# A change to a kernel

A Trainium2 kernel in raw Bass. Each change is traced through the code before it is run; then its result is given, and at the end why.

## The inputs

From the reference program:

~~~python
D_MODEL = 1024
BATCH = 1
SEQ = 256
DEPTH = 1
N_MEM = 256
EPS = 1e-5
NEG = -1e30
BIG = 1e30
N_HEADS_A = 8
N_KV_A = 2
HG_A = N_HEADS_A // N_KV_A
DH_A = 64
CMP_BLOCK = 32
CMP_STRIDE = 16
SUB_PER_CMP = CMP_BLOCK // CMP_STRIDE
SLC_BLOCK = 64
SUB_PER_SLC = SLC_BLOCK // CMP_STRIDE
N_SEL = 16
WINDOW = 512
PHI_HIDDEN = 128
Q_BLOCK = 64
N_HEADS_B = 4
DH_B = 128
CONV_K = 4
CHUNK = 64
NSA_Q = N_HEADS_A * DH_A
NSA_KV = N_KV_A * DH_A
NSA_GATES = 3 * N_HEADS_A
M_INNER = N_HEADS_B * DH_B
IN_COLS = NSA_Q + 6 * NSA_KV + NSA_GATES + 2 * M_INNER + 2 * N_HEADS_B + 2 * D_MODEL
N_HEADS_X = 4
DH_X = D_MODEL // N_HEADS_X
N_EXPERTS = 32
TOP_K = 4
D_FF = D_MODEL
SWIGLU_LIMIT = 7.0
SWIGLU_ALPHA = 1.702
MOE_BLOCK = 256
kernel_name = 'hybrid_nsa_mlstm_moe_block'
~~~

The reference program's inputs, by name, type and shape:

~~~text
x: float32 [1, 256, 1024]
mem: float32 [1, 256, 1024]
g_mix: float32 [1, 1024]
w_in: float32 [1, 1024, 4384]
pe_cmp_k: float32 [1, 32, 64]
pe_cmp_v: float32 [1, 32, 64]
w_phi1_k: float32 [1, 2048, 128]
w_phi2_k: float32 [1, 128, 64]
w_phi1_v: float32 [1, 2048, 128]
w_phi2_v: float32 [1, 128, 64]
w_conv: float32 [1, 4, 512]
b_conv: float32 [1, 512]
w_q_m: float32 [1, 4, 128, 128]
w_k_m: float32 [1, 4, 128, 128]
w_v_m: float32 [1, 4, 128, 128]
b_i: float32 [1, 4]
b_f: float32 [1, 4]
mh_gain: float32 [1, 512]
skip_m: float32 [1, 512]
w_up_a: float32 [1, 512, 1024]
w_up_b: float32 [1, 512, 1024]
w_o_mix: float32 [1, 1024, 1024]
g_x: float32 [1, 1024]
g_mem: float32 [1, 1024]
w_q_x: float32 [1, 1024, 1024]
w_k_x: float32 [1, 1024, 1024]
w_v_x: float32 [1, 1024, 1024]
w_o_x: float32 [1, 1024, 1024]
g_ffn: float32 [1, 1024]
w_router: float32 [1, 1024, 32]
b_router: float32 [1, 32]
w_gu: float32 [1, 32, 1024, 2048]
b_gu: float32 [1, 32, 2048]
w_down: float32 [1, 32, 1024, 1024]
b_down: float32 [1, 32, 1024]
g_final: float32 [1024]
~~~

## The kernel

This version passes the check below. Parts that the changes do not touch are left out, as marked.

~~~python
from contextlib import ExitStack
import concourse.bass as bass
from concourse import mybir
F32 = mybir.dt.float32
I32 = mybir.dt.int32
ALU = mybir.AluOpType
ACT = mybir.ActivationFunctionType
AX = mybir.AxisListType
P = 128
T = 256
TT = T // P
D = 1024
C = D // P
EPS = 1e-5
NEG = -1e30
HA, DA = 8, 64
PAIRS = HA // 2
CMP_BLOCK, CMP_STRIDE = 32, 16
NCMP = T // CMP_STRIDE - 1
CW = 16
HM, DM = 4, 128
HX = 4
NE, TOPK = 32, 4
SLOTS = 64
MORE = T // SLOTS - 1
NBLK = NE + T * TOPK // SLOTS - 1
BCOL = 48
# ... lines 28 to 37 left out
SLOT_N = 6
SLOT_W = 4096
PIECES = ["q", "kcvs", "kwg", "xm", "phik", "phiv", "op", "ga0", "ga1", "gb0", "gb1",
          "kx0", "kx1", "vx0", "vx1", "ua", "ub", "om0", "om1", "qx0", "qx1", "ox0", "ox1"]
LAST_USE = {"q": "q1", "kcvs": "ksvs", "kwg": "if", "xm": "xm1", "phik": "cmpB", "phiv": "cmpB", "op": "op1",
            "ga0": "ga1", "ga1": "ga3", "gb0": "gb1", "gb1": "gb3", "kx0": "kx1", "kx1": "kx3", "vx0": "vx1",
            "vx1": "vx3", "ua": "ub3", "ub": "ub3", "om0": "om0_1", "om1": "om1_1", "qx0": "qx1", "qx1": "qx3",
# ... lines 45 to 51 stand in the diff
    return [f"{k}{n}" for k, n in FILL[2 * step:2 * step + 2]]
def group_order():
    g = ["gmix", "tm0", "tm1", "tm2", "tm3", "q0", "q1", "vec", "kcvc", "ksvs", "kwvw", "gn", "if", "xm0", "xm1",
# ... lines 55 to 81 left out
BANKS = 8
ROUTING = [("rt", 4), ("slot", 5), ("pos", 7), ("cnt", 6), ("rank", 7), ("meta", 6), ("blk", 7)]
def placed_groups():
    at, uses = {}, [0] * BANKS
    for name, b in [(name, i % BANKS) for i, name in enumerate(group_order())] + ROUTING:
        at[name] = (b, uses[b])
# ... lines 88 to 90 left out
YB = 0
GBK, UBK, XBK, ZBK = 4, 5, 6, 7
def program(nc, A, out):
    ctx = ExitStack()
    with ctx:
        def sb(name, shape, dt=F32):
            return ctx.enter_context(nc.sbuf_tensor(name, shape, dt))
        def sem(name):
            return ctx.enter_context(nc.semaphore(name))
# ... lines 100 to 115 stand in the diff
        r_p = r_tp[:, HM * T:2 * HM * T]
        r_dm = sb("r_dm", [P, 2 * 2 * T])
# ... lines 118 to 131 stand in the diff
        def small(n):
            small_at[0] += n
            assert small_at[0] <= 512
# ... lines 135 to 157 left out
        gain2 = small(C)
        x_tok = r_x[:].rearrange("p (t d) -> p t d", t=TT)
# ... lines 160 to 164 left out
        hT = r_hT.rearrange("p (c t) -> p c t", c=C)
        memT = r_memT[:].rearrange("p (c t) -> p c t", c=C)
        oxT = memT
# ... lines 168 to 184 stand in the diff
        conv = r_tmp.rearrange("p (h t) -> p h t", h=HM)
        hs = r_tmp.rearrange("p (t h e) -> p t h e", t=TT, h=HM)
# ... lines 187 to 193 stand in the diff
        junk = {"mix": r_hT, "mem": r_memT, "x": r_xs, "ffn": r_xs}
        lg = r_gb[:, 0:64].rearrange("p (t e) -> p t e", t=TT)
        lgm = r_gb[:, 64:128].rearrange("p (t e) -> p t e", t=TT)
        top = r_gb[:, 128:144].rearrange("p (t e) -> p t e", t=TT)
        mask = r_gb[:, 144:208].rearrange("p (t e) -> p t e", t=TT)
        gexp = r_gb[:, 208:272].rearrange("p (t e) -> p t e", t=TT)
        gate = r_gb[:, 272:336].rearrange("p (t e) -> p t e", t=TT)
# ... lines 201 to 207 stand in the diff
        sel3 = r_gb[0:NE, 880:880 + MORE * 16].rearrange("p (c b) -> p c b", c=MORE)
        rank = r_gb[0:NE, 928:928 + MORE]
        blksel4 = r_gb[:, 944:944 + BCOL]
        blksel = blksel4[0:NE]
        blkoff = r_gb[0:NE, 992:992 + BCOL]
        idx16 = r_gb[:, 1040:1056]
        strict = r_gb[:, 1056:1056 + T]
        mT = r_gb[0:NE, 1312:1568]
# ... lines 216 to 229 stand in the diff
        xg = r_memT[:].rearrange("p (b c s) -> p b c s", b=2, c=C)
        gact, uact, sig, hact = (r_ga[:, 512:1024], r_ga[:, 1024:1536], r_ga[:, 1536:2048], r_kx[:, 0:512])
        hactT = r_kx[:, 512:1024].rearrange("p (c n s) -> p c n s", c=4, n=2)
# ... lines 233 to 237 left out
        loaded = [sem(f"loaded{i}") for i in range(SLOT_N)]
        freed = [sem(f"freed{i}") for i in range(SLOT_N)]
        filled = [sem(f"filled{i}") for i in range(BANKS)]
        drained = [sem(f"drained{i}") for i in range(BANKS)]
        vrow_clear, vec_loaded, gmix_loaded = sem("vrow_clear"), sem("vec_loaded"), sem("gmix_loaded")
        x_loaded, mem_loaded = sem("x_loaded"), sem("mem_loaded")
        small_loaded, wm_loaded, x_again, wr_loaded = sem("small_loaded"), sem("wm_loaded"), sem("x_again"), sem("wr_loaded")
        late_loaded, gfin_loaded = sem("late_loaded"), sem("gfin_loaded")
        odd_loaded = [sem(f"odd_loaded{j}") for j in range(HEADS)]
        odd_freed = [sem(f"odd_freed{j}") for j in range(HEADS)]
        consts, p_chain = sem("consts"), sem("p_chain")
        v_chain, a_chain = sem("v_chain"), sem("a_chain")
        sq_done, msq_ready = sem("sq_done"), sem("msq_ready")
        std_ready, xs_ready = sem("std_ready"), sem("xs_ready")
        gate_e, blk_ready, gelu_in = sem("gate_e"), sem("blk_ready"), sem("gelu_in")
        gelu_e, gelu_done = sem("gelu_e"), sem("gelu_done")
        fabs_ready, softp_ready = sem("fabs_ready"), sem("softp_ready")
        rows_ready, em_done = sem("rows_ready"), sem("em_done")
        conv_ready, silu_e, xc_ready = sem("conv_ready"), sem("silu_e"), sem("xc_ready")
        cm_in, cm_e, cm_done = sem("cm_in"), sem("cm_e"), sem("cm_done")
        s_max, s_exp = sem("s_max"), sem("s_exp")
        s_fac, s_prob = sem("s_fac"), sem("s_prob")
        dm_e, var_ready, lstd_ready = sem("dm_e"), sem("var_ready"), sem("lstd_ready")
        hn_ready, merged_ready = sem("hn_ready"), sem("merged_ready")
        cx_max, cx_inv, cx_prob = sem("cx_max"), sem("cx_inv"), sem("cx_prob")
        r_top, r_exp, r_gate = sem("r_top"), sem("r_exp"), sem("r_gate")
        r_ovf, r_sel = sem("r_ovf"), sem("r_sel")
        place_ready, placeg_ready = sem("place_ready"), sem("placeg_ready")
        gathered, xg_ready = sem("gathered"), sem("xg_ready")
        g_limited, sig_done, h_ready = sem("g_limited"), sem("sig_done"), sem("h_ready")
        cur_ready, ht_done, hT_ready, g_chain = sem("cur_ready"), sem("ht_done"), sem("hT_ready"), sem("g_chain")
        pt_done, scat_ready = sem("pt_done"), sem("scat_ready")
        yslot_ready, scattered = sem("yslot_ready"), sem("scattered")
        fin_sq, fin_v, fin_std = sem("fin_sq"), sem("fin_v"), sem("fin_std")
        out_ready, out_sem = sem("out_ready"), sem("out_sem")
        slot_of, need = {}, {}
# ... lines 274 to 278 left out
        eslot = {name: (len(PIECES) + j) % SLOT_N for j, name in enumerate(EXPERT_PIECES)}
        def bank(name):
            return ps[:, AT[name][0], :]
# ... lines 282 to 284 left out
        def filled_of(eng, name):
            b, turn = AT[name]
            eng.wait_ge(filled[b], turn + 1)
# ... lines 288 to 294 left out
        gu_dram = A["w_gu"].rearrange("l e (j p k) n -> (l e) j p k n", k=2, p=P)
        dn_dram = A["w_down"].rearrange("l e (j p k) n -> (l e) j p k n", k=4, p=P)
        more = slice(NE, NE + 16)
        block = ctx.enter_context(nc.Block())
        @block.sync
        def _(sp):
            sp.dma_start(gmix, A["g_mix"][0].rearrange("(c p) -> c p", p=P)).then_inc(gmix_loaded, 16)
            x_dram = A["x"][0].rearrange("(t p) d -> p t d", p=P)
            for t in range(TT):
                sp.dma_start(x_tok[:, t], x_dram[:, t]).then_inc(x_loaded, 16)
            def piece(name):
# ... lines 306 to 336 left out
                for dst, src in pairs:
                    sp.dma_start(dst, src).then_inc(loaded[s], 16)
            piece("q")
            m_dram = A["mem"][0].rearrange("(t p) d -> p t d", p=P)
            for t in range(TT):
                sp.dma_start(mem_tok[:, t], m_dram[:, t]).then_inc(mem_loaded, 16)
            sp.wait_ge(vrow_clear, 1)
            for name, r, n in (("g_x", R_X, C), ("g_mem", R_MEM, C), ("g_ffn", R_FFN, C),
                               ("b_conv", R_BC, HM), ("mh_gain", R_GAIN, HM), ("skip_m", R_SKIP, HM)):
                sp.dma_start(vrow[r:r + n, :], A[name][0].rearrange("(c p) -> c p", p=P)).then_inc(vec_loaded, 16)
            sp.dma_start(vrow[R_WC:R_WC + 4 * HM, :], A["w_conv"][0].rearrange("r (c p) -> (r c) p", p=P))\
                .then_inc(vec_loaded, 16)
            for r, name in ((R_PEK, "pe_cmp_k"), (R_PEV, "pe_cmp_v")):
                for g in range(2):
                    sp.dma_start(vrow[r:r + CMP_BLOCK, g * DA:(g + 1) * DA], A[name][0]).then_inc(vec_loaded, 16)
            for name in ("kcvs", "kwg", "xm"):
                piece(name)
            sp.wait_ge(consts, 1)
            sp.dma_start(bif[0:HM, 0:1], A["b_i"][0].rearrange("(h a) -> h a", a=1)).then_inc(small_loaded, 16)
            sp.dma_start(bif[0:HM, 1:2], A["b_f"][0].rearrange("(h a) -> h a", a=1)).then_inc(small_loaded, 16)
            sp.dma_start(w2[:, 0], A["w_phi2_k"][0]).then_inc(small_loaded, 16)
            sp.dma_start(w2[:, 1], A["w_phi2_v"][0]).then_inc(small_loaded, 16)
            sp.dma_start(brow, A["b_router"].partition_broadcast(P)[:, 0]).then_inc(small_loaded, 16)
            for k, name in enumerate(("w_q_m", "w_k_m", "w_v_m")):
                sp.dma_start(wm[:, k], A[name][0].rearrange("h d e -> d h e")).then_inc(wm_loaded, 16)
            for name in PIECES[4:]:
                piece(name)
            def expert_piece(e, j):
# ... lines 365 to 370 left out
                sp.dma_start(dst, src).then_inc(loaded[s], 16)
            def first_block(part):
                for j in part:
                    filled_of(sp, LAST_USE[PIECES[len(PIECES) + j - SLOT_N]])
# ... lines 375 to 384 stand in the diff
                    expert_piece(p * 2, j)
            def others(i):
                for j in range(HEADS, 6):
                    sp.wait_ge(freed[eslot[EXPERT_PIECES[j]]], i)
# ... lines 389 to 398 stand in the diff
            first_block(range(4, 6))
            sp.wait_ge(sq_done, 8)
            odd_half(1, 2, 1)
            filled_of(sp, "rt")
# ... lines 403 to 414 left out
                even_heads(p + 1)
# ... lines 416 to 421 stand in the diff
                with sp.Fori(NE, nblk) as i:
                    e = sp.value_load(cnt_i[0:1, bass.ds(i - (NE - 1), 1)], min_val=0, max_val=NE - 1)
                    for j in range(6):
                        sp.wait_ge(freed[eslot[EXPERT_PIECES[j]]], i - NE // 2 if j < HEADS else i)
                        expert_piece(e, j)
            for t in range(TT):
                sp.wait_ge(out_ready, t + 1)
                sp.dma_start(out[0, t * P:(t + 1) * P], x_tok[:, t]).then_inc(out_sem, 16)
            sp.wait_ge(out_sem, 16 * TT)
        @block.gpsimd
        def _(pool):
            count = [0]
            def link(ins):
# ... lines 435 to 454 stand in the diff
                                   base=P * t - (CMP_BLOCK - 1), pattern=[[-CMP_STRIDE, CW]], channel_multiplier=1)
                last = pool.affine_select(out=mmaskc[:, t], in_=ones[:, 0:CW], compare_op=ALU.is_ge, fill=0.0,
# ... lines 457 to 474 stand in the diff
            link(pool.memset(blksel4, 0.0))
            pool.memset(blkoff, 0.0)
            for q in range(4):
                link(pool.affine_select(out=blksel4[:, 0:NE], in_=blksel4[:, 0:NE], compare_op=ALU.not_equal, fill=1.0,
# ... lines 479 to 487 stand in the diff
            def link(ins):
                count[0] += 1
                ins.then_inc(a_chain, 1)
                act.wait_ge(a_chain, count[0])
# ... lines 492 to 540 left out
            drained_of(act, "vec")
            gained("te0", memT, R_MEM, 0)
            gained("te2", memT, R_MEM, 2)
            copy("op0", so[:, 0], bank("op0"), ACT.Tanh, scale=0.5)
            act.wait_ge(gelu_in, 1)
# ... lines 546 to 552 stand in the diff
                kind, n = name[:2], int(name[2])
# ... lines 554 to 561 left out
            for h in range(HA + 1):
# ... lines 563 to 580 left out
                if h == 1:
                    for m in range(HM):
                        filled_of(act, f"mq{m}")
                        nc.scalar.activation(mqk[:, m, 0], bank(f"mq{m}")[:, 0:T], ACT.Copy)
                        nc.scalar.activation(mqk[:, m, 1], bank(f"mq{m}")[:, T:2 * T], ACT.Copy,
                                             scale=float(DM) ** -0.5).then_inc(drained[AT[f"mq{m}"][0]], 1)
# ... lines 587 to 594 left out
                    nc.scalar.activation(hst, lnm, ACT.Sqrt).then_inc(lstd_ready, 1)
# ... lines 596 to 606 stand in the diff
                act.wait_ge(cx_max, h + 1)
# ... lines 608 to 627 left out
            cross_scale(1)
# ... lines 629 to 637 stand in the diff
            for t in range(TT):
                last = nc.scalar.activation(gexp[:, t], lg[:, t], ACT.Exp, bias=negtop[:, t:t + 1])
            last.then_inc(r_exp, 1)
            def block_steps(i):
                act.wait_ge(g_limited, i + 1)
                nc.scalar.activation(sig, gact, ACT.Sigmoid, scale=1.702).then_inc(sig_done, 1)
                act.wait_ge(pt_done, i + 1)
                nc.scalar.activation(scat, ps[:, GBK, 0:T], ACT.Copy).then_inc(scat_ready, 1)
                act.wait_ge(freed[eslot["dn1"]], i + 1)
                nc.scalar.activation(y_slot, ps[:, ZBK, :], ACT.Copy).then_inc(yslot_ready, 1)
# ... lines 648 to 664 left out
        def _(pe):
            mm = nc.tensor.matmul
            def begin(name):
                b, turn = AT[name]
                if turn:
                    pe.wait_ge(drained[b], turn)
                return ps[:, b, :]
            def end(name, ins):
                ins.then_inc(filled[AT[name][0]], 1)
# ... lines 674 to 707 left out
            w = wslot("q", C, 512)
            for n in range(2):
# ... lines 710 to 716 stand in the diff
            feature_group("ksvs", [stationary(w, 2)], hT)
# ... lines 718 to 793 left out
            def filler(name):
                kind, n = name[:2], int(name[2])
                half = f"{kind}{n // 2}"
# ... lines 797 to 810 left out
            for h in range(HA + 1):
# ... lines 812 to 826 left out
                if h < HA:
                    c, half, g = h // 2, h % 2, h // PAIRS
# ... lines 829 to 911 left out
            drained_of(pe, "pv3")
# ... lines 913 to 985 left out
            pe.wait_ge(wr_loaded, 16)
# ... lines 987 to 990 left out
            for t in range(TT):
                for n in range(2):
                    b = YB + 2 * t + n
                    drained_of(pe, [name for name in AT if AT[name][0] == b][-1])
                    mm(ps[:, b, :], ident[:], x_tok[:, t, n * 512:(n + 1) * 512], start=True, stop=False,
                       skip_group_check=True)
# ... lines 997 to 1014 left out
            def scatter():
                for t in range(TT):
                    for n in range(2):
                        half = slice(n * SLOTS, (n + 1) * SLOTS)
# ... lines 1019 to 1021 left out
            def halves(bk, stationary_, moving, start, stop):
                for n in range(2):
                    last = mm(ps[n * SLOTS:(n + 1) * SLOTS, bk, :], stationary_, moving(n), start=start, stop=stop,
                              skip_group_check=True)
                return last
            def slots_by_expert():
# ... lines 1028 to 1030 left out
                for t in range(TT):
                    last = mm(o[0:NE, T + t * P:T + t * P + P], mask[:, t], ident[:], start=True, stop=True)
                end("pos", last)
# ... lines 1034 to 1040 stand in the diff
            def further_ranks():
                pe.wait_ge(r_ovf, 1)
                o = begin("rank")
                mm(o[0:NE, 0:MORE], strict[0:NE, 0:NE], ovf, start=True, stop=False)
                end("rank", mm(o[0:NE, 0:MORE], ones[0:NE, 0:NE], ovs, start=False, stop=True))
            def further_tables():
                pe.wait_ge(r_sel, 1)
                o = begin("meta")
                mm(o[0:1, 0:16], eidx[0:NE, 0:1], blksel[:, more], start=True, stop=True)
                end("meta", mm(o[0:1, 16:16 + MORE], ones[0:NE, 0:1], ovf, start=True, stop=True))
                o = begin("blk")
# ... lines 1052 to 1069 stand in the diff
                w = ring[:, s].rearrange("p (k n) -> p k n", k=2 if j < 4 else 4)
                return lambda k, a: w[:, k, a:a + 512]
# ... lines 1072 to 1077 left out
            def gate_up(xs_, i, heads_used, odd, after):
                for j in range(4):
# ... lines 1080 to 1084 left out
                    last.then_inc(odd_freed[j] if odd and j < HEADS else freed[eslot[EXPERT_PIECES[j]]], 1)
                    after(j)
            def turn_places():
                for t in range(TT):
                    last = nc.tensor.transpose(ps[:, GBK, t * P:(t + 1) * P], placeg[:, t], ident[:])
                last.then_inc(pt_done, 1)
            def turn_hidden():
# ... lines 1092 to 1104 stand in the diff
                    gates_and_counts()
# ... lines 1106 to 1113 left out
            def expert_block(i, pair, buf, odd, with_tables=False):
                pe.wait_ge(xg_ready, pair * 2 + 2)
# ... lines 1116 to 1126 left out
                if not (is_block(i, NE - 2) or is_block(i, NE - 1)):
                    pe.wait_ge(place_ready, pair + 2)
# ... lines 1129 to 1132 left out
                if not is_block(i, NE - 1):
                    pe.wait_ge(cur_ready, i + 2)
# ... lines 1135 to 1141 stand in the diff
                pe.wait_ge(cur_ready, i + 1)
# ... lines 1143 to 1147 left out
                turn_places()
# ... lines 1149 to 1155 stand in the diff
            def four_blocks(n, tables_in=None):
                for e in range(4):
                    expert_block(n * 4 + e, n * 2 + e // 2, e // 2, e % 2, e == tables_in)
# ... lines 1159 to 1162 left out
            drained_of(pe, "slot")
# ... lines 1164 to 1170 stand in the diff
            with pe.Fori(1, 6) as n:
# ... lines 1172 to 1182 left out
        def _(dve):
            count = [0]
            V = nc.vector
            def link(ins):
                count[0] += 1
                ins.then_inc(v_chain, 1)
                dve.wait_ge(v_chain, count[0])
# ... lines 1190 to 1209 left out
            drain("gmix", V.tensor_copy(vT[:, 0:C], bank("gmix")[:, 0:C]))
# ... lines 1211 to 1217 left out
            drain("vec", V.tensor_copy(vT[:, C:P], bank("vec")[:, C:P]))
            drained_of(dve, "vec")
# ... lines 1220 to 1290 left out
            drain("cmp2", V.tensor_copy(vc[0:NCMP], bank("cmp2")[0:NCMP, 2 * CW:2 * CW + P]
                                        .rearrange("p (g d) -> p g d", g=2)))
            for g in range(2):
                name = ("csA", "csB")[g]
                filled_of(dve, name)
                for t in range(TT):
                    s = bank(name)[:, t * PAIRS * CW:(t + 1) * PAIRS * CW].rearrange("p (c j) -> p c j", j=CW)
                    m = rmaskc[:, t, 0:NCMP].unsqueeze(1).broadcast_to([P, PAIRS, NCMP])
                    last = V.scalar_tensor_tensor(out=pcmp[:, t].rearrange("p (c e) j -> p c e j", e=2)[:, :, g, 0:NCMP],
                                                  in0=s[:, :, 0:NCMP], scalar=float(DA) ** -0.5, in1=m,
# ... lines 1301 to 1307 stand in the diff
                .then_inc(cm_in, 1)
            dve.wait_ge(cm_e, 1)
# ... lines 1310 to 1319 left out
            drain("mt", V.tensor_copy(cmcol, bank("mt")[:, 0:16].rearrange("p (k t h) -> p k t h", k=2, t=TT)))
# ... lines 1321 to 1327 stand in the diff
                    filled_of(dve, name)
                    drain(name, V.tensor_copy(vx[:, n % 2, (n // 2) * 512:(n // 2) * 512 + 512], bank(name)))
            for h in range(HA + 1):
# ... lines 1331 to 1353 left out
                if h == 1:
                    for t in range(TT):
                        filled_of(dve, f"mv{t}")
                        drain(f"mv{t}", V.tensor_copy(mv[:, t, :, 0:DM], bank(f"mv{t}").rearrange("p (h e) -> p h e", h=HM)))
# ... lines 1358 to 1373 left out
                if 2 <= h <= 5:
# ... lines 1375 to 1383 left out
                    name = f"ms{m}"
# ... lines 1385 to 1391 stand in the diff
                    for m in range(HM):
                        drained_of(dve, f"mn{m}")
                    link(V.tensor_scalar(hsum, hsum, 1.0 / DM, None, ALU.mult))
# ... lines 1395 to 1399 left out
                    V.tensor_scalar(lnm, lnm, 1.0 / DM, EPS, ALU.mult, ALU.add).then_inc(var_ready, 1)
# ... lines 1401 to 1443 left out
            dve.wait_ge(x_again, 16)
# ... lines 1445 to 1485 left out
            V.tensor_scalar(negtop.unsqueeze(2), top[:, :, 0:1], -1.0, None, ALU.mult).then_inc(r_top, 1)
# ... lines 1487 to 1514 left out
            def pick_expert(i):
                V.tensor_copy(cur, blksel4[:, bass.ds(i, 1)].broadcast_to([P, SLOTS])).then_inc(cur_ready, 1)
# ... lines 1517 to 1531 left out
            def further_blocks():
                filled_of(dve, "pos")
                link(V.tensor_copy(mT, bank("pos")[0:NE, T:2 * T]))
                link(V.scalar_tensor_tensor(out=posT, in0=bank("pos")[0:NE, 0:T], scalar=1024.0, in1=mT, op0=ALU.add,
# ... lines 1536 to 1542 stand in the diff
                    last = V.tensor_scalar(ovf[:, c:c + 1], cnt, float(SLOTS * (c + 1)), None, ALU.is_gt)
# ... lines 1544 to 1560 left out
                V.scalar_tensor_tensor(out=blkoff[:, more], in0=sel3[:, 2], scalar=-float(3 * SLOTS),
                                       in1=blkoff[:, more], op0=ALU.mult, op1=ALU.add).then_inc(r_sel, 1)
# ... lines 1563 to 1569 left out
                drain("blk", V.tensor_copy(gate_b[:, :, more], bank("blk")[:, 32:64].rearrange("p (t b) -> p t b", t=TT)))
            def places_with_gates(i):
                for t in range(TT):
# ... lines 1573 to 1580 stand in the diff
                dve.wait_ge(g_chain, i * 2 + 1)
                V.scalar_tensor_tensor(out=uact, in0=uact, scalar=1.0, in1=gact, op0=ALU.add, op1=ALU.mult)\
                    .then_inc(g_chain, 1)
                dve.wait_ge(g_chain, i * 2 + 2)
                dve.wait_ge(sig_done, i + 1)
                V.tensor_tensor(hact, uact, sig, ALU.mult).then_inc(h_ready, 1)
# ... lines 1587 to 1593 stand in the diff
                if not odd and not is_block(i, NE - 2):
# ... lines 1595 to 1601 stand in the diff
                    take_half(i + 2, XBK, 1 - buf, odd)
                hidden_turned(i)
            def late_steps(i):
                find_slots(i, 1)
# ... lines 1606 to 1620 stand in the diff
            with dve.Fori(1, 6) as n:
# ... lines 1622 to 1630 left out
            dve.wait_ge(gfin_loaded, 16)
# ... lines 1632 to 1639 left out
_INS = ["x", "mem", "g_mix", "w_in", "pe_cmp_k", "pe_cmp_v", "w_phi1_k", "w_phi2_k", "w_phi1_v", "w_phi2_v",
        "w_conv", "b_conv", "w_q_m", "w_k_m", "w_v_m", "b_i", "b_f", "mh_gain", "skip_m", "w_up_a", "w_up_b",
        "w_o_mix", "g_x", "g_mem", "w_q_x", "w_k_x", "w_v_x", "w_o_x", "g_ffn", "w_router", "b_router",
        "w_gu", "b_gu", "w_down", "b_down", "g_final"]
def kernel(**inputs):
    import numpy as _np
# ... lines 1646 to 1652 stand in the diff
        arrays[f"in_{name}_dram"] = a
# ... lines 1654 to 1658 left out
~~~

## The check

Each version is built for the chip and then run in the instruction-level simulator with its race detector on. The run must end, and the outputs must be finite and agree with the reference within bounds. A version can fail by a data race, a semaphore race, a deadlock, NaN or inf, wrong values, a read of memory that it has not written, or a refusal by the build. The simulator fills memory that was never written with NaN and refuses most reads of bytes that still belong to an earlier tile. The race detector takes semaphore waits and drains, with what follows from them, as order. Queue order serves between TensorE's matmuls and transposes, except in the row-tile case below; on another engine it does not order a compute instruction's write after an earlier compute instruction's read, whatever the distance. It also counts as data races, when nothing orders them, two engines on one PSUM bank and 32-partition quadrant, reads included; two matmuls from different row tiles of one tiling mode into one bank and quadrant; and two Pool instructions in which different Q7 cores both read or both write the same 16 partitions, the cores being counted from each operand's start partition. A wait on an engine's compute instruction covers its earlier compute instructions. Most reads of SBUF or PSUM bytes last written under another tensor's name are refused, padding included.

## Change 1, to the kernel above

~~~diff
--- before.py
+++ after.py
@@ -45,7 +45,7 @@
             "ox0": "ro0_1", "ox1": "ro1_1"}
 DMAS = {"kwg": 2, "phik": 2, "phiv": 2}
 EXPERT_PIECES = ["gu0", "gu1", "gu2", "gu3", "dn0", "dn1"]
-HEADS = 3
+HEADS = 5
 FILL = [("ga", n) for n in range(4)] + [("gb", n) for n in range(4)] + \
        [("kx", n) for n in range(4)] + [("vx", n) for n in range(4)]
 def filler_names(step):
@@ -100,16 +100,18 @@
         ps = ctx.enter_context(nc.psum_tensor("ps", [P, BANKS, 512], F32))
         ring = sb("ring", [P, SLOT_N, SLOT_W])
         r_x = sb("r_x", [P, TT * D])
-        r_odd = [sb(f"r_odd{j}", [P, SLOT_W]) for j in range(HEADS)]
+        r_odd = [sb(f"r_odd{j}", [P, SLOT_W]) for j in range(4)]
+        r_gbx = sb("r_gbx", [P, 1672 + SLOT_W])
+        r_odd.append(r_gbx[:, 1672:1672 + SLOT_W])
         r_at, r_mem = r_odd[0][:, 0:TT * D], r_odd[0][:, TT * D:SLOT_W]
         r_tp, r_hT = r_odd[1][:, 0:2 * HM * T], r_odd[1][:, 2 * HM * T:SLOT_W]
         r_xmc, r_xs = r_odd[2][:, 0:2 * HM * T], r_odd[2][:, 2 * HM * T:SLOT_W]
         r_memT = sb("r_memT", [P, C * T])
         r_kx = sb("r_kx", [P, C * T])
         r_ga = sb("r_ga", [P, C * T])
-        r_gb = sb("r_gb", [P, C * T])
-        r_q = sb("r_q", [P, PAIRS * T])
-        r_so = sb("r_so", [P, TT * 512])
+        r_gb = r_gbx[:, 0:C * T]
+        r_q = r_gbx[:, C * T:C * T + PAIRS * T]
+        r_so = r_gbx[:, C * T + PAIRS * T:C * T + PAIRS * T + TT * 512]
         r_xm = r_xmc[:, 0:HM * T]
         r_xc = r_xmc[:, HM * T:2 * HM * T]
         r_tmp = r_tp[:, 0:HM * T]
@@ -118,14 +120,19 @@
         kskw = r_at[:, 0:4 * T].rearrange("p (b g t) -> p b g t", b=2, g=2)
         vsvw = r_at[:, 4 * T:6 * T].rearrange("p (b t e) -> p b t e", b=2, t=TT)
         kcvc = r_at[:, 6 * T:8 * T].rearrange("p (b t) -> p b t", b=2)
-        mv = sb("mv", [P, TT, HM, DM + 4])
-        vrow = sb("vrow", [P, P])
+        early_at = [0]
+        def early(n):
+            early_at[0] += n
+            assert early_at[0] <= SLOT_W
+            return r_odd[3][:, early_at[0] - n:early_at[0]]
+        mv = early(TT * HM * (DM + 4)).rearrange("p (t h e) -> p t h e", t=TT, h=HM)
+        vrow = early(P)
         vT = sb("vT", [P, P])
-        w2 = sb("w2", [P, 2, DA])
+        w2 = early(2 * DA).rearrange("p (k d) -> p k d", k=2)
         ident = sb("ident", [P, P])
         ones = sb("ones", [P, T])
-        causal = sb("causal", [P, T])
-        upper = sb("upper", [P, P])
+        causal = early(T)
+        upper = early(P)
         sm = sb("sm", [P, 512])
         cnt_i = sb("cnt_i", [1, 32], I32)
         small_at = [0]
@@ -168,17 +175,17 @@
         kx = r_kx[:].rearrange("p (c t) -> p c t", c=C)
         wm = r_kx[:, 0:3 * HM * DM].rearrange("p (k h e) -> p k h e", k=3, h=HM)
         sga = r_ga[:].rearrange("p (c t) -> p c t", c=C)
-        sgb = r_gb[:].rearrange("p (c t) -> p c t", c=C)
+        sgb = r_gb.rearrange("p (c t) -> p c t", c=C)
         rows = r_gb[0:HM, :].rearrange("p (k t) -> p k t", k=8)
         qx = sgb
-        qT = r_q[:].rearrange("p (c t) -> p c t", c=PAIRS)
+        qT = r_q.rearrange("p (c t) -> p c t", c=PAIRS)
         yaT = qT
         pr = r_p.rearrange("p (t b k) -> p t b k", t=2, b=2)
-        pcmp = sb("pcmp", [P, TT, HA, CW])
+        pcmp = early(TT * HA * CW).rearrange("p (t h j) -> p t h j", t=TT, h=HA)
         vc = kcvc[:, 0, 0:P].rearrange("p (g d) -> p g d", g=2)
         mrow = kcvc[0:HM, 1]
         gmix = kcvc[0:C, 0, 0:P]
-        so = r_so[:].rearrange("p (t d) -> p t d", t=TT)
+        so = r_so.rearrange("p (t d) -> p t d", t=TT)
         xm = r_xm.rearrange("p (h t) -> p h t", h=HM)
         ybT = xm
         xc = r_xc.rearrange("p (h t) -> p h t", h=HM)
@@ -187,7 +194,7 @@
         blocks = r_dm[:, 0:2 * CMP_BLOCK * NCMP].rearrange("p (k s j) -> p k s j", k=2, s=CMP_BLOCK)
         dm = r_dm[:].rearrange("p (b s t) -> p b s t", b=2, s=2)
         px = [r_p.rearrange("p (t m) -> p t m", t=4), r_tmp.rearrange("p (t m) -> p t m", t=4)]
-        wr = r_q[:, 512:512 + C * NE].rearrange("p (c e) -> p c e", c=C)
+        wr = r_kx[:, 1536:1536 + C * NE].rearrange("p (c e) -> p c e", c=C)
         hid_rows, hidT, hid2 = r_p[:, 0:P], r_p[:, P:2 * P], r_p[:, 2 * P:3 * P]
         gelT = r_p[:, 3 * P:4 * P].rearrange("p (g k j) -> p g k j", g=2, k=2)
         pxT = r_dm[:].rearrange("p (b m t) -> p b m t", b=2, m=2)
@@ -201,7 +208,7 @@
         gsum = r_gb[:, 336:340]
         negtop = r_gb[:, 340:342]
         posT = r_gb[0:NE, 352:608]
-        gateT = r_gb[0:NE, 608:864]
+        gateT4 = r_gb[:, 608:864]
         cnt = r_gb[0:NE, 864:865]
         ovf = r_gb[0:NE, 868:868 + MORE]
         ovs = r_gb[0:NE, 872:872 + MORE]
@@ -216,14 +223,14 @@
         metas = r_gb[0:1, 1568:1568 + 32]
         eidx = r_gb[:, 1600:1602]
         lge = r_gb[:, 1608:1672].rearrange("p (t e) -> p t e", t=TT)
-        pos_b = r_q[:, 0:TT * BCOL].rearrange("p (t b) -> p t b", t=TT)
-        gate_b = r_q[:, TT * BCOL:2 * TT * BCOL].rearrange("p (t b) -> p t b", t=TT)
-        iota_s = r_q[:, 256:256 + 2 * SLOTS]
-        cur = r_q[:, 400:400 + SLOTS]
+        pos_b = r_kx[:, 1536:1536 + TT * BCOL].rearrange("p (t b) -> p t b", t=TT)
+        gate_b = r_kx[:, 1536 + TT * BCOL:1536 + 2 * TT * BCOL].rearrange("p (t b) -> p t b", t=TT)
+        iota_s = r_kx[:, 1792:1792 + 2 * SLOTS]
+        cur = r_kx[:, 1920:1920 + SLOTS]
         bgu_rows = r_ga[:, 0:512]
-        bdn_rows = r_so[0:NE, :]
+        bdn_rows = r_dm[:, 768:1024]
         gfin = r_xmc[:, 0:D]
-        odd_slot = [r.rearrange("p (k n) -> p k n", k=2) for r in r_odd]
+        odd_slot = [r_odd[j].rearrange("p (k n) -> p k n", k=2 if j < 4 else 4) for j in range(HEADS)]
         x_rows = r_x[:].rearrange("p (t j q k) -> p t j k q", t=TT, j=4, k=2)
         gain_ffn = gain2.unsqueeze(2).broadcast_to([P, C, SLOTS])
         gain_half = [gain2[:, 4 * q:4 * q + 4].unsqueeze(2).broadcast_to([P, 4, 2 * SLOTS]) for q in range(2)]
@@ -375,10 +382,12 @@
                     expert_piece(0, j)
             def odd_half(e, j, k):
                 sp.dma_start(odd_slot[j][:, k], gu_dram[e, j][:, k]).then_inc(odd_loaded[j], 16)
+            def odd_piece(e, j):
+                sp.dma_start(odd_slot[j], gu_dram[e, j] if j < 4 else dn_dram[e, j - 4]).then_inc(odd_loaded[j], 16)
             def odd_heads(p):
                 for j in range(HEADS):
                     sp.wait_ge(odd_freed[j], p)
-                    sp.dma_start(odd_slot[j], gu_dram[p * 2 + 1, j]).then_inc(odd_loaded[j], 16)
+                    odd_piece(p * 2 + 1, j)
             def even_heads(p):
                 for j in range(HEADS):
                     sp.wait_ge(freed[eslot[EXPERT_PIECES[j]]], p)
@@ -389,10 +398,13 @@
                     expert_piece(i, j)
             first_block(range(2))
             filled_of(sp, "pv3")
+            odd_piece(1, 3)
             odd_half(1, 0, 0)
             filled_of(sp, "ub3")
             odd_half(1, 2, 0)
             first_block(range(2, 4))
+            filled_of(sp, "sx3")
+            odd_piece(1, 4)
             filled_of(sp, "ox3")
             odd_half(1, 0, 1)
             odd_half(1, 1, 0)
@@ -416,6 +428,9 @@
             others(NE - 2)
             odd_heads(NE // 2 - 1)
             others(NE - 1)
+            sp.wait_ge(odd_freed[2], NE // 2)
+            sp.dma_start(gfin, A["g_final"].rearrange("(a d) -> a d", a=1).partition_broadcast(P))\
+                .then_inc(gfin_loaded, 16)
             drained_of(sp, "meta")
             nblk = sp.value_load(cnt_i[0:1, 0:1], min_val=NE, max_val=NBLK)
             with sp.If(nblk > NE):
@@ -435,20 +450,20 @@
                 count[0] += 1
                 ins.then_inc(p_chain, 1)
                 pool.wait_ge(p_chain, count[0])
-            pool.memset(vrow[:], 0.0).then_inc(vrow_clear, 1)
+            pool.memset(vrow, 0.0).then_inc(vrow_clear, 1)
             pool.memset(hid_rows, 0.0)
             link(pool.memset(ident[:], 0.0))
             pool.memset(ones[:], 1.0)
             pool.memset(sm[:], 0.0)
             pool.memset(cnt_i[:], 0)
-            pool.memset(mv[:], 1.0)
-            pool.memset(pcmp[:], 0.0)
-            pool.memset(causal[:], 0.0)
+            pool.memset(mv, 1.0)
+            pool.memset(pcmp, 0.0)
+            pool.memset(causal, 0.0)
             link(pool.affine_select(out=ident[:], in_=ident[:], compare_op=ALU.not_equal, fill=1.0, base=0,
                                     pattern=[[-1, P]], channel_multiplier=1))
             pool.affine_select(out=causal[:, P:T], in_=causal[:, P:T], compare_op=ALU.is_ge, fill=NEG, base=0,
                                pattern=[[-1, P]], channel_multiplier=1)
-            pool.affine_select(out=upper[:], in_=ones[:, 0:P], compare_op=ALU.is_ge, fill=0.0, base=0,
+            pool.affine_select(out=upper, in_=ones[:, 0:P], compare_op=ALU.is_ge, fill=0.0, base=0,
                                pattern=[[1, P]], channel_multiplier=-1)
             for t in range(TT):
                 pool.affine_select(out=rmaskc[:, t], in_=rmaskc[:, t], compare_op=ALU.is_ge, fill=NEG,
@@ -457,18 +472,8 @@
                                           base=P * t - (CMP_BLOCK - 1), pattern=[[-CMP_STRIDE, CW]],
                                           channel_multiplier=1)
             last.then_inc(consts, 1)
-            filled_of(pool, "pv3")
-            pool.dma_start(x_tok, A["x"][0].rearrange("(t p) d -> p t d", p=P)).then_inc(x_again, 16)
-            filled_of(pool, "om1_1")
-            for q in range(4):
-                pool.dma_start(bgu_rows[q * NE:(q + 1) * NE, :], A["b_gu"][0][:, q * 512:(q + 1) * 512])\
-                    .then_inc(late_loaded, 16)
-            pool.dma_start(bdn_rows, A["b_down"][0]).then_inc(late_loaded, 16)
-            pool.dma_start(gain2.rearrange("p (j k) -> p j k", k=2), A["g_ffn"][0].rearrange("(j p k) -> p j k", p=P, k=2))\
-                .then_inc(late_loaded, 16)
             filled_of(pool, "sx3")
             filled_of(pool, "pt1")
-            pool.dma_start(wr, A["w_router"][0].rearrange("(c p) e -> p c e", p=P)).then_inc(wr_loaded, 16)
             pool.iota(idx16, pattern=[[1, 16]], base=0, channel_multiplier=0, allow_small_or_imprecise_dtypes=True)
             pool.iota(eidx, pattern=[[0, 2]], base=0, channel_multiplier=1, allow_small_or_imprecise_dtypes=True)
             pool.iota(iota_s, pattern=[[0, 2], [1, SLOTS]], base=0, channel_multiplier=0, allow_small_or_imprecise_dtypes=True)
@@ -479,9 +484,6 @@
                                         base=-q * NE, pattern=[[-1, NE]], channel_multiplier=1))
             pool.affine_select(out=strict, in_=ones[:], compare_op=ALU.is_gt, fill=0.0, base=0,
                                pattern=[[1, T]], channel_multiplier=-1).then_inc(consts, 1)
-            pool.wait_ge(odd_freed[2], NE // 2)
-            pool.dma_start(gfin, A["g_final"].rearrange("(a d) -> a d", a=1).partition_broadcast(P))\
-                .then_inc(gfin_loaded, 16)
         @block.scalar
         def _(act):
             count = [0]
@@ -546,7 +548,7 @@
             nc.scalar.activation(hid2, hid2, ACT.Tanh, scale=0.7978845608028654).then_inc(gelu_e, 1)
             copy("op1", so[:, 1], bank("op1"), ACT.Tanh, scale=0.5)
             act.wait_ge(cm_in, 1)
-            nc.scalar.activation(pcmp[:], pcmp[:], ACT.Exp).then_inc(cm_e, 1)
+            nc.scalar.activation(pcmp, pcmp, ACT.Exp).then_inc(cm_e, 1)
             drained_of(act, "mt")
             nc.scalar.activation(emcol, cmcol[:, 1], ACT.Exp, scale=-1.0).then_inc(em_done, 1)
             def filler(name):
@@ -596,11 +598,18 @@
                 if h >= 2 and h % 2 == 0:
                     c = h // 2 - 1
                     copy(f"pv{c}", yaT[:, c], bank(f"pv{c}")[:, 0:T])
+                if h == HA:
+                    act.dma_start(x_tok, A["x"][0].rearrange("(t p) d -> p t d", p=P)).then_inc(x_again, 16)
                 if h < HA - 1:
                     for name in filler_names(h)[1:]:
                         filler(name)
             square_root_table()
             squares(2, "x", x_tok, "om")
+            for q in range(4):
+                act.dma_start(bgu_rows[q * NE:(q + 1) * NE, :], A["b_gu"][0][:, q * 512:(q + 1) * 512])\
+                    .then_inc(late_loaded, 16)
+            act.dma_start(gain2.rearrange("p (j k) -> p j k", k=2), A["g_ffn"][0].rearrange("(j p k) -> p j k", p=P, k=2))\
+                .then_inc(late_loaded, 16)
             copy("qx0", qx[:, 0:2], bank("qx0").rearrange("p (c t) -> p c t", c=2))
             copy("qx1", qx[:, 2:4], bank("qx1").rearrange("p (c t) -> p c t", c=2))
             def cross_exp(h):
@@ -629,9 +638,13 @@
             cross_exp(2)
             cross_scale(2)
             cross_exp(3)
+            act.dma_start(wr, A["w_router"][0].rearrange("(c p) e -> p c e", p=P)).then_inc(wr_loaded, 16)
             cross_scale(3)
             for h in range(HX):
                 cross_out(h)
+            for q in range(4):
+                act.dma_start(bdn_rows[q * NE:(q + 1) * NE, :], A["b_down"][0][:, q * T:(q + 1) * T])\
+                    .then_inc(late_loaded, 16)
             square_root_table()
             squares(3, "ffn", x_tok, "ro")
             act.wait_ge(r_top, 1)
@@ -710,7 +723,7 @@
                 last = feature_group(f"q{n}", [stationary(w, 2 * n), stationary(w, 2 * n + 1)], hT, ready=chunks_of("tm"))
                 end(f"q{n}", last)
             pe.wait_ge(vec_loaded, 16 * 11)
-            end("vec", nc.tensor.transpose(begin("vec")[:, 0:P], vrow[:], ident[:]))
+            end("vec", nc.tensor.transpose(begin("vec")[:, 0:P], vrow, ident[:]))
             weights("kcvs")
             w = wslot("kcvs", C, 512)
             end("kcvc", feature_group("kcvc", [stationary(w, 0), stationary(w, 1)], hT))
@@ -1034,7 +1047,8 @@
             def gates_and_counts():
                 o = begin("cnt")
                 for t in range(TT):
-                    mm(o[0:NE, t * P:(t + 1) * P], gate[:, t], ident[:], start=True, stop=True)
+                    for q in range(4):
+                        mm(o[q * NE:(q + 1) * NE, t * P:(t + 1) * P], gate[:, t], ident[:], start=True, stop=True)
                 for t in range(TT):
                     last = mm(o[0:NE, T:T + 1], mask[:, t], ones[:, 0:1], start=(t == 0), stop=(t == 1))
                 end("cnt", last)
@@ -1052,18 +1066,19 @@
                 for t in range(TT):
                     mm(o[:, t * 16:(t + 1) * 16], posT[:, t * P:(t + 1) * P], blksel[:, more], start=True, stop=False)
                     mm(o[:, t * 16:(t + 1) * 16], ones[0:NE, 0:P], blkoff[:, more], start=False, stop=True)
-                    last = mm(o[:, (2 + t) * 16:(3 + t) * 16], gateT[:, t * P:(t + 1) * P], blksel[:, more],
+                    last = mm(o[:, (2 + t) * 16:(3 + t) * 16], gateT4[0:NE, t * P:(t + 1) * P], blksel[:, more],
                               start=True, stop=True)
                 end("blk", last)
             def down_biases():
                 drained_of(pe, "cnt")
                 for t in range(TT):
-                    for n in range(2):
-                        mm(ps[:, YB + 2 * t + n, :], gateT[:, t * P:(t + 1) * P], bdn_rows[:, n * 512:(n + 1) * 512],
-                           start=False, stop=False, skip_group_check=True)
+                    for q in range(4):
+                        strip = slice(q * NE, (q + 1) * NE)
+                        mm(ps[:, YB + 2 * t + q // 2, (q % 2) * T:(q % 2 + 1) * T], gateT4[strip, t * P:(t + 1) * P],
+                           bdn_rows[strip, :], start=False, stop=False, skip_group_check=True)
             def piece_rows(j, uses, odd):
                 if odd and j < HEADS:
-                    pe.wait_ge(odd_loaded[j], uses * 16 + 32)
+                    pe.wait_ge(odd_loaded[j], uses * 16 + (32 if j < 3 else 16))
                     return lambda k, a: odd_slot[j][:, k, a:a + 512]
                 s = eslot[EXPERT_PIECES[j]]
                 pe.wait_ge(loaded[s], uses * 16 + (16 * dmas[s] + 16))
@@ -1092,13 +1107,13 @@
                 for c in range(4):
                     last = nc.tensor.transpose(ps[:, ZBK, c * P:(c + 1) * P], hact_rows[:, c], ident[:])
                 last.then_inc(ht_done, 1)
-            def down(i, odd):
+            def down(i, heads_used, odd):
                 for j in range(2):
-                    w = piece_rows(4 + j, i, odd)
+                    w = piece_rows(4 + j, heads_used if 4 + j < HEADS else i, odd)
                     for k in range(4):
                         last = halves(ZBK, hactT[:, k, j], lambda n: w(k, n * 512), j == 0 and k == 0,
                                       j == 1 and k == 3)
-                    last.then_inc(freed[eslot[EXPERT_PIECES[4 + j]]], 1)
+                    last.then_inc(odd_freed[4 + j] if odd and 4 + j < HEADS else freed[eslot[EXPERT_PIECES[4 + j]]], 1)
             def tables(j):
                 if j == 0:
                     slots_by_expert()
@@ -1135,7 +1150,7 @@
                     pe.wait_ge(scat_ready, i + 1)
                     biases()
                 pe.wait_ge(hT_ready, i + 1)
-                down(i, odd)
+                down(i, pair, odd)
             def late_block(i):
                 pe.wait_ge(place_ready, i - (NE // 2 - 1))
                 gather_late()
@@ -1149,7 +1164,7 @@
                 pe.wait_ge(h_ready, i + 1)
                 turn_hidden()
                 pe.wait_ge(hT_ready, i + 1)
-                down(i, False)
+                down(i, i - NE // 2, False)
                 pe.wait_ge(yslot_ready, i + 1)
                 pe.wait_ge(scat_ready, i + 1)
                 scatter()
@@ -1164,7 +1179,7 @@
             pe.wait_ge(place_ready, 1)
             gather_half(XBK, 0)
             gather_half(ZBK, 1)
-            pe.wait_ge(late_loaded, 16 * 6)
+            pe.wait_ge(late_loaded, 16 * 9)
             pe.wait_ge(cur_ready, 1)
             biases()
             four_blocks(0)
@@ -1301,7 +1316,7 @@
                                                   op0=ALU.mult, op1=ALU.add)
                 drain(name, last)
             drained_of(dve, "csB")
-            pflat = pcmp[:].rearrange("p t h j -> p (t h) j")
+            pflat = pcmp.rearrange("p t h j -> p (t h) j")
             valid = pflat[:, :, 0:NCMP]
             link(V.tensor_reduce(cst, valid, AX.X, ALU.max))
             V.tensor_tensor(valid, valid, cst.unsqueeze(2).broadcast_to([P, TT * HA, NCMP]), ALU.subtract)\
@@ -1321,7 +1336,7 @@
             drained_of(dve, "mt")
             drained_of(dve, "op0")
             drained_of(dve, "op1")
-            link(V.tensor_scalar(r_so[:], r_so[:], 0.5, 0.5, ALU.mult, ALU.add))
+            link(V.tensor_scalar(r_so, r_so, 0.5, 0.5, ALU.mult, ALU.add))
             def filler(name):
                 kind, n = name[:2], int(name[2])
                 if kind == "vx":
@@ -1385,7 +1400,7 @@
                     filled_of(dve, name)
                     dve.wait_ge(dm_e, m + 1)
                     link(V.tensor_tensor(dm[:, m % 2, :, 0:P], dm[:, m % 2, :, 0:P],
-                                         upper[:].unsqueeze(1).broadcast_to([P, 2, P]), ALU.mult))
+                                         upper.unsqueeze(1).broadcast_to([P, 2, P]), ALU.mult))
                     flat = r_dm[:, (m % 2) * 512:(m % 2) * 512 + 384]
                     drain(name, V.tensor_tensor(flat, flat, bank(name)[:, 0:384], ALU.mult))
                 if h == 6:
@@ -1536,7 +1551,7 @@
                                             op1=ALU.mult))
                 drain("pos", V.tensor_scalar(posT, posT, -1024.0, None, ALU.add))
                 filled_of(dve, "cnt")
-                V.tensor_copy(gateT, bank("cnt")[0:NE, 0:T])
+                V.tensor_copy(gateT4, bank("cnt")[:, 0:T])
                 drain("cnt", V.tensor_copy(cnt, bank("cnt")[0:NE, T:T + 1]))
                 drained_of(dve, "cnt")
                 for c in range(MORE):
@@ -1573,8 +1588,8 @@
                     last = V.tensor_scalar(placeg[:, t], iota_s, pos_b[:, t, bass.ds(i, 1)],
                                            gate_b[:, t, bass.ds(i, 1)], ALU.is_equal, ALU.mult)
                 last.then_inc(placeg_ready, 1)
-            def hidden(i):
-                dve.wait_ge(freed[eslot["gu3"]], i + 1)
+            def hidden(i, pair, odd):
+                dve.wait_ge(odd_freed[3] if odd else freed[eslot["gu3"]], pair + 1)
                 V.tensor_scalar(gact, ps[:, GBK, :], 7.0, None, ALU.min).then_inc(g_limited, 1)
                 V.tensor_scalar(uact, ps[:, UBK, :], -7.0, 7.0, ALU.max, ALU.min).then_inc(g_chain, 1)
                 dve.wait_ge(g_limited, i + 1)
@@ -1587,7 +1602,7 @@
             def hidden_turned(i):
                 dve.wait_ge(ht_done, i + 1)
                 V.tensor_copy(hactT.rearrange("p c n s -> p (c n s)"), ps[:, ZBK, :]).then_inc(hT_ready, 1)
-            def block_steps(i, buf, odd, with_tables=False):
+            def block_steps(i, pair, buf, odd, with_tables=False):
                 if not is_block(i, 0):
                     dve.wait_ge(scat_ready, i)
                 places_with_gates(i)
@@ -1595,7 +1610,7 @@
                     find_slots(i + 2, 2)
                 if with_tables:
                     further_blocks()
-                hidden(i)
+                hidden(i, pair, odd)
                 if not is_block(i, NE - 1):
                     pick_expert(i + 1)
                 if not (is_block(i, NE - 2) or is_block(i, NE - 1)):
@@ -1606,15 +1621,15 @@
                 pick_expert(i)
                 take_late(i)
                 places_with_gates(i)
-                hidden(i)
+                hidden(i, i - NE // 2, False)
                 hidden_turned(i)
                 dve.wait_ge(scat_ready, i + 1)
             def four_blocks(n, tables_in=None):
                 for e in range(4):
-                    block_steps(n * 4 + e, e // 2, e % 2, e == tables_in)
+                    block_steps(n * 4 + e, n * 2 + e // 2, e // 2, e % 2, e == tables_in)
             find_slots(0, 2)
             pick_expert(0)
-            dve.wait_ge(late_loaded, 16 * 6)
+            dve.wait_ge(late_loaded, 16 * 9)
             take_half(0, XBK, 0, 0)
             take_half(1, ZBK, 0, 1)
             four_blocks(0)
@@ -1646,7 +1661,7 @@
     import concourse.bacc as _bacc
     from concourse import mybir as _mybir
     from concourse.bass_utils import run_bass_kernel_spmd as _run
-    nc = _bacc.Bacc("TRN2", target_bir_lowering=False, num_devices=1)
+    nc = _bacc.Bacc("TRN2", target_bir_lowering=False, num_devices=1, dynamic_dma_scratch_size=1024)
     arrays, args = {}, {}
     for name in _INS:
         a = _np.ascontiguousarray(inputs[name])
~~~

### Trace

1. The hunks, in order.
- `HEADS` goes from 3 to 5: five `odd_loaded`/`odd_freed` semaphores.
- `r_odd[0..3]` are tensors; `r_odd[4]` is `r_gbx[:, 1672:5768]`. `r_gb`, `r_q`, `r_so` become `r_gbx` columns 0:2048, 2048:3072, 3072:4096.
- `mv`, `vrow`, `w2`, `causal`, `upper`, `pcmp` move into `r_odd[3]` through `early`.
- `wr`, `pos_b`, `gate_b`, `iota_s`, `cur` move to `r_kx` 1536 and up; `gateT4` has 128 partitions; `bdn_rows` becomes `r_dm[:, 768:1024]`; `odd_slot[4]` has k=4.
- SP gains `odd_piece(1, 3)` after `pv3`, `odd_piece(1, 4)` after `sx3`, and the `gfin` load.
- Pool loses its DMAs and three waits; ACT takes `x_tok`, `bgu_rows`, `gain2`, `wr`, `bdn_rows`.
- PE: `gates_and_counts` writes four column tiles; `down_biases` uses four partition strips; `piece_rows` and `down` take new counts; `late_loaded` 16*9.
- DVE: `gateT4` copy, `hidden(i, pair, odd)`, `late_loaded` 16*9.
- Build: `dynamic_dma_scratch_size=1024`.

2. Space, bytes per partition. `early`: 1056+128+128+256+128+256 = 1952 elements, under 4096.
Before: `ring` 98304, `r_x` 8192, `r_odd` 49152, `r_memT`, `r_kx`, `r_ga`, `r_gb` 32768, `r_q`, `r_so`, `r_dm` 12288, the six early tensors 7808, `vT`, `ident`, `ones`, `sm`, `cnt_i` 4224: 212736.
After: 98304 + 8192 + 65536 + 23072 (`r_gbx`) + 24576 + 4096 + 4224 = 228000.
The Trainium skill, "SBUF — State Buffer", gives 224 KiB active, 229376. Less the 1024 of scratch, about 228200 remain, about 200 above the sum. With the old 16 KiB scratch the limit was about 212,800, about 100 above the old sum, so unprinted tensors took at most about 100. It fits, provided the scratch argument counts bytes per partition.

3. `down_biases` by hand, with `YB = 0`, NE = 32, T = 256.
- t=0, q=0: strip 0:32, output `ps[:, 0, 0:256]`.
- t=0, q=1: strip 32:64, output `ps[:, 0, 256:512]`.
- t=0, q=2: strip 64:96, bank 1, columns 0:256. q=3: strip 96:128, bank 1, columns 256:512.
- t=1 repeats this in banks 2 and 3.
Both operands, `gateT4[strip, ...]` and `bdn_rows[strip, :]`, start at partition 32q, so K=32. The Trainium skill, "TensorE: Matmul & The Clock Gate", says the row position of a tile follows the operands' start partition, and that K=32 matmuls in distinct row groups run concurrently. So q=0 is row tile 0 and q=1 is row tile 32, in the same tiling mode (K=32, M=128).

4. Do q=0 and q=1 share bank and quadrant? Both write bank 0 on all 128 partitions, so all four quadrants. Disjoint columns do not help: the Trainium skill, "PSUM — Partial Sum Buffer", states that different row tiles may not access one bank at the same time, that software has to synchronise them, and that such writes raised the collision error. Is there a wait between them? The only wait in the function is `drained_of(pe, "cnt")`, ahead of both loops. The matmuls carry no `then_inc`, and the check excludes queue order across row tiles. The old loop used partitions 0:32 for every matmul, one row tile, one bank per matmul. The new pairs (q0,q1) and (q2,q3) are a PSUM bank conflict on every schedule. The call of `down_biases` is in lines left out; it supplies `b_down`, in the table stage of the expert blocks.

5. `gates_and_counts`. The operands `gate[:, t]` and `ident[:]` start at partition 0 with K=128; outputs go to partitions 32q:32q+32 of bank 6. These are column tiles in different quadrants of one row tile, so there is no conflict. Each `start=True` clears bits only, and nothing accumulates onto the gate columns. All 128 partitions × 0:256 are written before `end("cnt", last)`, which `filled_of(dve, "cnt")` awaits before the `gateT4` copy.

6. `odd_piece(1, 3)` overwrites all of `r_odd[3]` after `filled_of(sp, "pv3")`. Are the early tensors dead? `vrow` and `w2` serve groups `vec` and `cmp2`, before the head loop; `pcmp` serves `cs*` there, and its later readers are left out. `mv` is written at h=1 and `upper` is read for h=2..5; DVE's `h == 6` step follows `drained_of(dve, f"mn{m}")`. `pv3` is copied at h=8 (c = 8//2−1 = 3), and it depends on DVE work for head 7, later on that queue. The readers of `causal` are left out.

7. `odd_piece(1, 4)` overwrites `r_gbx` 1672:5768 after `filled_of(sp, "sx3")`. That covers `qx` chunks 6 (part) and 7, `yaT` and `so`. `qx` is read by the `sx` matmuls, the last being `sx3`; `yaT` by groups up to `ua3`, earlier on PE. The routing views of `r_gb` end with `lge` at 1672, just below. `wr`, `pos_b`, `cur` and `bdn_rows` have left `r_q` and `r_so`, so nothing late remains there.

8. The ACT DMAs.
- `x_tok` at h=8 follows `copy("pv3", ...)`, the condition Pool had, given that `copy` waits on the fill.
- `bgu_rows` overwrites `sga` columns 0:512 after `squares(2, "x", x_tok, "om")`; Pool waited on `om1_1`. The body of `squares` is left out.
- `wr` overwrites `kx` chunk 6 after `cross_exp(3)`, whose `act.wait_ge(cx_max, h + 1)` follows the scores of head 3, the last reader of `kx`.
- `bdn_rows` overlaps `pxT[:, 1, 1]` (768:1024) and is issued after `cross_out(3)`, whose body is left out.
`late_loaded` counts 4+1+4 = 9 DMAs, 144, matching both waits at the full total.

9. `r_kx` 1536 up. `wr` spans 1536:1792; `pos_b` 1536:1632 and `gate_b` 1632:1728 overlap it, and are written after the router matmul `rt` has read `wr`, through `slot` and the gates. `iota_s` 1792:1920 is written by Pool after `filled_of(pool, "sx3")`, kept. `cur` 1920:1984 is clear of `hact` and `hactT` (0:1024). The removed Pool waits on `pv3` and `om1_1` are implied by `sx3`.

10. Counts. For j<3 expert 1 arrives in two halves, 32; for j=3,4 in one DMA, 16. Pair p then needs 16p+16: p=0 16, p=1 32, p=15 256, with `odd_heads(p)` waiting `odd_freed[j] >= p`. Among blocks 0 to 31, `freed[gu3]` and `freed[dn0]` now rise on even blocks only: `hidden` waits pair+1 (block 2: 2; block 30: 16). Late block 32 waits 32−16+1 = 17, and SP waits `i - NE // 2` = 16 for j<5. `dn1` (j=5) keeps `i`, agreeing with ACT's `freed[eslot["dn1"]]`, i+1. `others(i)` now loads j=5 alone. `first_block` loads all six for expert 0. These agree; no deadlock shows.

11. `gfin` on SP waits `odd_freed[2] >= 16`, raised by block 31's gate-up, whose pieces SP has already issued. It overwrites `r_odd[2]` columns 0:1024 after their last read.

12. Weighing. Space fits by about 200 bytes, so a build refusal is possible but not shown. The moved DMAs close or rest on lines left out. The conflict of steps 3 and 4 is certain on every schedule: `down_biases` issues matmuls from row tiles 0 and 32 back to back into bank 0 with no wait. The forecast is a data race, a PSUM bank conflict.

Verdict before the run: it fails with a data race (chance of passing: 10 in 100).

### Result

The version failed with a data race.

~~~text
PsumBankConflict: PSUM bank conflict (core 0): PE WRITE(ps) and the earlier PE WRITE(ps) both use PSUM bank 0, partitions 0-31, and nothing orders them: the earlier instruction is PE instruction #2821 and engine PE is only synchronized with PE instructions through #2796. PSUM collision: two Tensor Engine matmuls from different row tiles (stationary operands at SBUF partitions 0 and 32, tiling mode 32x128) write the same PSUM bank quadrant (partitions 0-127 and 0-127) without ordering. The PE array runs different row tiles of one tiling mode concurrently; on trn2 this is NRT error 1004 (PSUM_COLLISION) at 4 or more fp32 columns per matmul and silently wrong sums at 1-2 columns.
Prior Instruction I-3177 :  PE Matmult wait:S[drained6]>=18 out=[dt.float32@ps_set:[[4096, 128], [1, 256]]] in=[dt.float32@r_dm_set+768:[[1024, 32], [1, 256]], dt.float32@r_gbx_set+608:[[5768, 32], [1, 128]]] start_tensor_calc=False stop_tensor_calc=False tile_size=(32, 128) tile_position=(0, 0) 
Current Instruction I-3178 :  PE Matmult out=[dt.float32@ps_set+256:[[4096, 128], [1, 256]]] in=[dt.float32@r_dm_set+33536:[[1024, 32], [1, 256]], dt.float32@r_gbx_set+185184:[[5768, 32], [1, 128]]] start_tensor_calc=False stop_tensor_calc=False tile_size=(32, 128) tile_position=(32, 0) 
~~~

## Trying a fix

Steps 3 and 4 found this: PE I-3177, row tile 0, and I-3178, row tile 32, are `down_biases` at t=0, q=0 and q=1, both in bank 0. Completion must separate the tiles per bank; one wait between q=0,2 and q=1,3 does so and keeps the four strips.

~~~diff
--- before.py
+++ after.py
@@ -278,4 +278,5 @@
         fin_sq, fin_v, fin_std = sem("fin_sq"), sem("fin_v"), sem("fin_std")
         out_ready, out_sem = sem("out_ready"), sem("out_sem")
+        bias_half = sem("bias_half")
         slot_of, need = {}, {}
         dmas = [0] * SLOT_N
@@ -1072,9 +1073,14 @@
             def down_biases():
                 drained_of(pe, "cnt")
-                for t in range(TT):
-                    for q in range(4):
-                        strip = slice(q * NE, (q + 1) * NE)
-                        mm(ps[:, YB + 2 * t + q // 2, (q % 2) * T:(q % 2 + 1) * T], gateT4[strip, t * P:(t + 1) * P],
-                           bdn_rows[strip, :], start=False, stop=False, skip_group_check=True)
+                for first in range(2):
+                    for t in range(TT):
+                        for q in (first, first + 2):
+                            strip = slice(q * NE, (q + 1) * NE)
+                            last = mm(ps[:, YB + 2 * t + q // 2, (q % 2) * T:(q % 2 + 1) * T],
+                                      gateT4[strip, t * P:(t + 1) * P], bdn_rows[strip, :], start=False, stop=False,
+                                      skip_group_check=True)
+                    if first == 0:
+                        last.then_inc(bias_half, 1)
+                        pe.wait_ge(bias_half, 1)
             def piece_rows(j, uses, odd):
                 if odd and j < HEADS:
~~~

Before the wait, row tiles 0 and 64 use banks 0, 2 and 1, 3; after it, tiles 32 and 96 use the same banks, and the wait on the last of four matmuls covers all four. The count of 1 needs `down_biases` to run once, likely since `cnt` is placed once. The later blocks, with the new `odd_freed` and `freed` counts, were perhaps not reached by the failed run; by the printed lines they agree. A pass is expected. Chance of passing: 82 in 100.

The patched version passed the check.

The pass confirms that one wait on the fourth matmul orders the row tiles in banks 0 to 3, and that the later blocks that the run executed, with their new counts, hold in the simulator. Whether the run took the branch `nblk > NE` is not shown, and the patched version was not run on a chip. It cures the fault and keeps the four strips. The second half no longer overlaps the first, including pairs in different banks that needed no order. That `down_biases` runs once was inferred, its call being left out.

## Why change 1 failed

The rule is the one of step 4: different row tiles of one tiling mode may not write one bank and quadrant unsynchronised, even at disjoint columns. In the passing kernel every matmul of `down_biases` took both operands from partitions 0:32, one row tile, so queue order was enough.

A chip would be harmed: the message gives error 1004 from 4 fp32 columns per matmul, and these write 256 (not run on a chip).

The trace in hindsight. Steps 3 and 4 decided it, and they hold.

The space sums recount to 212736 and 228000; the build accepted the kernel, so the space fits, as step 2 concluded; the unit of the scratch argument is not shown by that. Step 4 rested on a left-out call of `down_biases`, and the failed run confirms that the function is reached. Steps 6 to 9 rested on left-out lines: the later readers of `pcmp` and `causal`, the bodies of `copy`, `squares` and `cross_out`, the last reader of `kx`, the order of groups up to `sx3`. The patched version keeps those moves unchanged, so they hold in the simulator; on a chip, not run.

To carry over. When a change splits matmul operands into 32-partition strips, list each matmul's operand start partition and output bank. Two different row tiles of one tiling mode that write the same bank and quadrant need a semaphore wait or a drain that covers the earlier matmul, even at disjoint columns.
